# A change to a kernel

A Trainium2 kernel in raw Bass. Each change is traced through the code before it is run; then its result is given, and at the end why.

## The inputs

From the reference program:

~~~python
D_MODEL = 2048
BATCH = 1
SEQ = 256
DEPTH = 2
PLE_DIM = 256
POOL_EXPAND = 2
E_POOL = POOL_EXPAND * D_MODEL
POOL_WINDOWS = (2, 4, 8, 16)
N_POOL_GROUPS = len(POOL_WINDOWS)
G_POOL = E_POOL // N_POOL_GROUPS
N_HEADS = D_MODEL // 128
Q_RANK = 512
KV_RANK = 512
NOPE_DIM = 128
ROPE_DIM = 64
V_DIM = 128
QK_DIM = NOPE_DIM + ROPE_DIM
E_MLA = N_HEADS * V_DIM
ROPE_THETA = 10000.0
Q_BLOCK = 128
SM_SCALE = QK_DIM ** -0.5
NEG_INF = -1e30
EPS = 1e-6
N_POOL_LAYERS = (DEPTH + 1) // 2
N_MLA_LAYERS = DEPTH // 2
MLA_IN_DIM = Q_RANK + KV_RANK + ROPE_DIM + E_MLA
DEPTH_2 = 1
MEM_LEN = 256
HEAD_DIM = 64
A_WIDTH = 3 * D_MODEL // 8
A_HEADS = A_WIDTH // HEAD_DIM
A_PATTERNS = ((128, 1), (512, 4), (2048, 16))
B_WIDTH = D_MODEL // 4
B_HEADS = B_WIDTH // HEAD_DIM
BLOCK_Q = 128
C_HEADS = 4
C_VW = 3 * D_MODEL // 8
C_DV = C_VW // C_HEADS
C_DK = C_DV // 2
C_KW = C_HEADS * C_DK
C_GATE_RANK = 16
C_GATE_TAU = 16.0
C_CHUNK = 64
MIX_WIDTH = A_WIDTH + B_WIDTH + C_VW
def setup_inputs(seed=0):
    out = dict(first_inputs(seed))
    for name, value in second_inputs(seed + 1).items():
        if name != "x":
            out[name + "_2"] = value
    return out
def setup_inputs(seed=0):
    import zlib
    import numpy as np
    out = dict(_drawn_inputs(seed))
    spreads = {}
    factors = {'pool_scale': 2.949,
     'mla_q_norm': 4.87,
     'mla_kv_norm': 3.716,
     'ple_norm': 8.0,
     'mem_norm_2': 8.0,
     'f_bias_2': 64.0,
     'c_gate_b_2': 7.554,
     'c_norm_2': 5.779,
     'norm_cross_2': 8.0,
     'conv_b_2': 38.233,
     'norm_ffn_2': 8.0}
    for name, (base, spread) in spreads.items():
        noise = np.random.default_rng([zlib.crc32(name.encode()), seed]).standard_normal(out[name].shape)
        drawn = base * np.exp(spread * noise) if base else spread * noise
        out[name] = __import__('jax').numpy.asarray(drawn.astype(out[name].dtype))
    for name, factor in factors.items():
        out[name] = (out[name] * factor).astype(out[name].dtype)
    return out
~~~

## The kernel

This version passes the check below. Parts that the changes do not touch are left out, as marked.

~~~python
import math
from collections import defaultdict
from contextlib import ExitStack, contextmanager
import numpy as np
import concourse.bass as bass
from concourse import mybir
F32, F32R, I32 = mybir.dt.float32, mybir.dt.float32r, mybir.dt.int32
ACT = mybir.ActivationFunctionType
ALU = mybir.AluOpType
AXX = mybir.AxisListType.X
D = 2048
T = 256
KT = D // 128
NCH = D // 512
# ... lines 15 to 31 left out
D_FF = 5504
FKT = D_FF // 128
BUCKETS, MAX_DIST = 32, 2048
# ... lines 35 to 43 left out
assert Z_FL == 8 * ZW and 12 * ZW <= Z_W - 16
# ... lines 45 to 54 stand in the diff
HEAD_UNITS = {c: UNITS_END["uq"] + sum(8 if kind == "gate" else 2 for kind, _ in HEAD_CHUNKS[:n + 1]) for n, c in enumerate(HEAD_CHUNKS)}
STEP_UNITS = [3, 3] + [2, 3] * 6 + [0] * 4
# ... lines 57 to 73 left out
    for _, name, row in GAINS:
# ... lines 75 to 85 left out
def shape_constants():
# ... lines 87 to 95 left out
    half = BUCKETS // 2
# ... lines 97 to 118 left out
class Tally:
    def __init__(self):
        self.n, self.reg, self.per = defaultdict(int), None, {}
    def at(self, name, k=0):
        v = self.n.get(name, 0) + k
        return self.reg * self.per[name] + v if self.reg is not None and self.per.get(name) else v
    def add(self, name, k=1):
        self.n[name] = self.n.get(name, 0) + k
    @contextmanager
    def loop(self, reg, turns, **per):
        begin = dict(self.n)
        self.reg, self.per = reg, per
        yield
        got = {k: v - begin.get(k, 0) for k, v in self.n.items() if v != begin.get(k, 0)}
        assert got == {k: v for k, v in per.items() if v}, f"loop counts {got}, said {per}"
        for k, v in got.items():
# ... lines 135 to 148 stand in the diff
    sems = {}
    def S(name):
        if name not in sems:
            sems[name] = ctx.enter_context(nc.semaphore(name))
        return sems[name]
    base = (nc.sbuf_base + 63) // 64 * 64
    limit = nc.sbuf_usable_end
    def at(name, off, shape, dt=F32):
        size = int(np.prod(shape[1:])) * 4
        assert base + off + size <= limit, (name, base + off + size - limit)
        return nc.alloc_sbuf_tensor_at(name, shape, dt, offset=base + off)[:]
    pos = [0]
    def fixed(name, shape, dt=F32):
# ... lines 162 to 164 left out
    raw = fixed("raw", [128, RAW, 1024])
    w_hi = fixed("w_hi", [128, RING, 1024], F32R)
    w_lo = fixed("w_lo", [128, RING, 1024], F32R)
# ... lines 168 to 171 left out
    junk = fixed("junk", [128, 512])
    sums = fixed("square_sums", [128, 16, 2, 4])
    ms = fixed("mean_square", [128, 16, 2])
    rt = fixed("root", [128, 16, 2])
    rstd = fixed("rstd", [128, 16, 2])
# ... lines 177 to 179 left out
    def arena(name, off, shape, dt=F32):
        return at(name, A0 + off, shape, dt)
# ... lines 182 to 202 left out
    pgain = arena("post_gain", 98304, [128, D])
    sig = arena("ple_gate", 106496, [128, 2, 2, 512])
    pfeat = arena("ple_features", 116736, [128, 2, T])
# ... lines 206 to 293 left out
    fy = arena("ffn_y", 32768, [128, FKT, T])
# ... lines 295 to 298 left out
    diag, fones = junk[:, 0:256].rearrange("p (t n) -> p t n", n=128), junk[:, 256:384]
# ... lines 300 to 306 stand in the diff
    def TB(b):
        return ps[:, 4 + b, :]
# ... lines 309 to 324 left out
    w_up, w_down = weights(a["w_up_2"][0]), weights(a["w_down_2"][0])
# ... lines 326 to 328 left out
    X_PIECES = [0, 2, 4, 8, 12, 16]
# ... lines 330 to 334 left out
    def products(eng, linear, more=0):
        eng.wait_ge(S("w_used"), UNITS_END[linear] + RING + more)
# ... lines 337 to 353 left out
    def chunk_out(eng, linear, c, of=4):
        n = CHUNKS_END[linear] - of + c
        eng.wait_ge(S(f"mm_free{n % 2}"), n // 2 + 2)
# ... lines 357 to 364 left out
    block = ctx.enter_context(nc.Block())
    @block.sync
    def _(sp):
# ... lines 368 to 377 left out
        def chunk(w, nkt, col, width=512):
            for kts in units_of(nkt, width):
                unit(w[:, kts[0]:kts[-1] + 1, bass.ds(col, width)], kts, width)
        def load(dst, src, sem):
            sp.dma_start(dst, src).then_inc(S(sem), 16)
# ... lines 383 to 410 left out
        with sp.Fori(0, 2) as g, t.loop(g, 2, unit=32):
# ... lines 412 to 426 left out
        for kind, c in HEAD_CHUNKS:
# ... lines 428 to 446 left out
        with sp.Fori(0, 10) as g, t.loop(g, 10, unit=16):
            chunk(w_up, KT, g * 512 + D_FF)
# ... lines 449 to 461 stand in the diff
        t = Tally()
        pe.sem_inc(S("w_used"), RING)
# ... lines 464 to 469 left out
        def to_bank(src, f0, tiles=2):
# ... lines 471 to 476 left out
        def xpose(src, nkt, ready=None):
# ... lines 478 to 481 left out
        def last_banks(n):
            total = t.n["bank"]
            def ready(k):
                if k % 2 == 0:
# ... lines 486 to 501 stand in the diff
                    if ready:
                        ready(k)
                    wh = w_hi[:, slot, n * width:(n + 1) * width]
                    wl = w_lo[:, slot, n * width:(n + 1) * width]
                    for tt in range(2):
                        tok = slice(tt * 128, tt * 128 + 128)
                        dst = MM(s, tt)[:, 0:width]
                        pe.matmul(dst, xhi[:, k, tok], wh, start=k == units[0][0], stop=False)
                        pe.matmul(dst, xhi[:, k, tok], wl, start=False, stop=False)
                        last = pe.matmul(dst, xlo[:, k, tok], wh, start=False, stop=k == units[-1][-1])
                last.then_inc(S("w_used"), 1)
                t.add("unit")
# ... lines 514 to 539 stand in the diff
                pass
        def feature_units(xs, nkt, banks, width=512, ready=None, first=True, halved=False):
            s = t.n.get("chunk", 0) % 2 if first else 1 - t.n.get("chunk", 0) % 2
            pe.wait_ge(S(f"mm_free{s}"), t.at(f"set{s}", 1))
            units = units_of(nkt, width)
            for kts in units:
                slot = t.n.get("unit", 0) % RING
                if not halved or kts[0]:
                    pe.wait_ge(S("w_lo"), t.at("unit", RAW + 1))
                for n, k in enumerate(kts):
# ... lines 550 to 552 left out
                    if halved and k == 1:
                        pe.wait_ge(S("w_lo"), t.at("unit", RAW + 1))
                    if ready:
                        ready(k)
                    for j in range(width // 128):
                        cols = slice(n * width + j * 128, n * width + j * 128 + 128)
# ... lines 559 to 569 left out
        def feature_pairs(xhi, xlo, nkt, width=512, ready=None):
            for _ in pair_units(xhi, xlo, nkt, width, ready):
                pass
        def pair_units(xhi, xlo, nkt, width=512, ready=None):
            s = t.n.get("chunk", 0) % 2
            pe.wait_ge(S(f"mm_free{s}"), t.at(f"set{s}", 1))
            units = units_of(nkt, width)
            for kts in units:
                slot = t.n.get("unit", 0) % RING
                pe.wait_ge(S("w_lo"), t.at("unit", RAW + 1))
                for n, k in enumerate(kts):
                    if ready:
                        ready(k)
                    for j in range(width // 128):
                        cols = slice(n * width + j * 128, n * width + j * 128 + 128)
# ... lines 585 to 595 left out
        def first_chunk(src, source_ready=None, width=512, banks_ready=None, run=chunk, early=0):
# ... lines 597 to 623 left out
        def linear(src, source_ready=None, banks_ready=None, early=0, last=None):
# ... lines 625 to 627 left out
        def columns(xhi=xh, xlo=xl, nkt=KT, turns=2, ready=None, width=512):
# ... lines 629 to 631 left out
        def split_ready(name, before=0):
            return lambda k: pe.wait_ge(S(name), before + k // 2 + 1) if k % 2 == 0 else None
        ready = lambda k: pe.wait_ge(S("x_split"), k // 2 + 1) if k % 2 == 0 and k else None
# ... lines 635 to 658 left out
        def pool_group(pooled, first=False):
# ... lines 660 to 669 left out
        for _ in range(10):
            pe.matmul(ps[:, 7, 0:128], onesq, onesq, start=True, stop=True)
        pool_group(pooled_ready(1), True)
        with pe.Fori(0, WB - 1) as g, t.loop(g, WB - 1, unit=UNITS_POOL, chunk=6, set0=3, set1=3):
            pool_group(pooled_ready(g * 2 + 3))
        pe.wait_ge(S("ident_in"), 16)
# ... lines 676 to 682 stand in the diff
                    if n == 0:
                        pooled = CHUNKS_END["pool"] - 1
                        pe.wait_ge(S(f"mm_free{pooled % 2}"), pooled // 2 + 2)
# ... lines 686 to 699 left out
        chunk(qlh, qll, 4, ready=q_banks[0])
# ... lines 701 to 707 left out
        for tt in range(2):
            last = pe.transpose(TB(b)[0:64, tt * 128:tt * 128 + 128], kpe[:, tt, :], ident)
        last.then_inc(S("t_full"), 1)
        for _ in range(3):
# ... lines 712 to 748 left out
        def mla_heads():
            S_BANK, P_BANK, O_BANK = (TB((t.n["bank"] + b) % 4) for b in range(1, 4))
# ... lines 751 to 785 left out
        for _ in out_units:
            pass
        for _ in range(NCH - 1):
# ... lines 789 to 796 left out
        chunk(xh, xl, KT, ready=keys_ready)
# ... lines 798 to 805 left out
        for u, _ in enumerate(z_units([8])):
# ... lines 807 to 812 left out
        for u, _ in enumerate(z_units([9])):
# ... lines 814 to 844 left out
        for u, _ in enumerate(z_units([10])):
# ... lines 846 to 869 left out
        for u, _ in enumerate(z_units([2])):
# ... lines 871 to 885 left out
        for _ in z_units([3]):
# ... lines 887 to 1010 left out
        chunk(xh, xl, KT, ready=key_turns)
        chunk(xh, xl, KT, ready=early_turns(h, lambda g: chunk_out(pe, "out2", g // 2), 6))
        first_chunk(h, lambda g: chunk_out(pe, "out2", g // 2), early=6)
        def cross_heads():
            values = chunk_units(xmh, xml, KT, ready=split_ready("mem_split", KT // 2))
            T_BANK, S_BANK, P_BANK, O_BANK = TB(0), (TB(1), TB(2)), (TB(3), TB(0)), (TB(1), TB(2))
# ... lines 1017 to 1076 left out
        for units in first_two:
            next(units)
        for units in first_two:
# ... lines 1080 to 1082 left out
        for u, _ in enumerate(chunk_units(xh[:, 12:16], xl[:, 12:16], 4)):
# ... lines 1084 to 1097 left out
        feature_chunk(xhl, KT, 1, ready=rstd_row)
        pe.wait_ge(S("ffn_row_read"), 1)
        with pe.Fori(0, 9) as g, t.loop(g, 9, unit=16, chunk=2, set0=1, set1=1):
            feature_chunk(xhl, KT, 0)
# ... lines 1102 to 1113 stand in the diff
        def hi(k):
            for _ in range(k):
                u = t.n.get("unit", 0)
                if t.reg is not None or u < TOTAL_UNITS:
                    slot = u % RAW
# ... lines 1119 to 1126 stand in the diff
            s = t.n.get("chunk", 0) % 2
            t.add("chunk")
            act.wait_ge(S("w_used"), t.at("unit", RING - LEAD))
            return s
        def skip(units):
            hi(units)
            t.add("chunk")
        def xpose_hi(dst, nkt, g0=None):
            for g in range(nkt // 2):
# ... lines 1136 to 1139 left out
                else:
                    for k in range(2):
                        last = act.activation(dst[:, 2 * g + k, :], bank[:, k * 256:k * 256 + 256], ACT.Copy,
                                              scale=gain[:, g0 + 2 * g + k:g0 + 2 * g + k + 1])
                last.then_inc(S("x_hi"), 1)
                t.add("bank")
        def square(src, dst, scale=1.0, width=512):
            if t.n.get("junk"):
                act.wait_ge(S("junk_written"), t.at("junk"))
# ... lines 1149 to 1198 left out
        def read_out(s, dst, func=ACT.Copy, scale=None, width=512):
# ... lines 1200 to 1210 left out
        def split_hi(dst, src, g, g0, gains=gain):
# ... lines 1212 to 1241 left out
        def lo_part_out(banks, dst=part, nt=4):
# ... lines 1243 to 1253 left out
        def y_hi(n):
            k = slice(Y_PIECES[n], Y_PIECES[n + 1])
            act.activation(yh[:, k, :], y32[:, k, :], ACT.Copy).then_inc(S("y_hi"), 1)
# ... lines 1257 to 1311 left out
        def layer_end(n, slot, next_groups):
            root(slot)
            for c in range(NCH):
                if c:
                    s = chunk(1)
                else:
                    s = t.n["chunk"] % 2
                    t.add("chunk")
                    act.wait_ge(S("w_used"), t.at("unit", RING - LEAD + 1))
# ... lines 1321 to 1326 left out
            for c in range(NCH):
                s = first_chunk(GAIN[f"ple{n}"], h, slot + 1, early=2) if c == 0 else chunk(8) if c < 3 else chunk_with(next_groups)
# ... lines 1329 to 1335 stand in the diff
        for c in range(NCH):
# ... lines 1337 to 1346 left out
        for tt in range(2):
            last = latent(s, tt, 0, MIN_W, 0, 4, 0)
        last.then_inc(S(f"mm_free{s}"), 1)
        s = chunk(8)
        more = Q_RANK - MIN_W
        for tt in range(2):
            latent(s, tt, 0, more, MIN_W, 4, 1)
            last = latent(s, tt, more, MIN_W, Q_RANK, 5, 0)
        last.then_inc(S(f"mm_free{s}"), 1)
# ... lines 1356 to 1361 left out
        for tt in range(2):
# ... lines 1363 to 1365 left out
        for tt in range(2):
# ... lines 1367 to 1617 left out
        def cross_heads():
            S_BANK, P_BANK, O_BANK = (TB(1), TB(2)), (TB(3), TB(0)), (TB(1), TB(2))
# ... lines 1620 to 1671 left out
        with act.Fori(0, 9) as g, t.loop(g, 9, unit=16, chunk=2, conv=1, part=2):
# ... lines 1673 to 1678 left out
        def square_out(c):
# ... lines 1680 to 1688 stand in the diff
            hi(2)
        hi(1)
# ... lines 1691 to 1713 stand in the diff
            act.wait_ge(S("last_added"), tt + 1)
            square(h[:, tt, 1536:2048], sums[:, 12, tt, 3:4])
            act.wait_ge(S("junk_written"), t.at("junk"))
            act.sem_inc(S("last_sums"), 1)
            act.wait_ge(S("last_mean_square"), tt + 1)
            act.activation(rt[:, 12, tt:tt + 1], ms[:, 12, tt:tt + 1], ACT.Sqrt).then_inc(S("last_root"), 1)
# ... lines 1720 to 1726 stand in the diff
        t = Tally()
        dve.sem_inc(S("w_lo"), RAW)
        for name in ("mm_free0", "mm_free1", "t_free0", "t_free1", "t_free2", "t_free3"):
            dve.sem_inc(S(name), 1)
        dve.sem_inc(S("gated"), 2)
        dve.sem_inc(S("part_free"), 1)
        dve.sem_inc(S("at_done"), 4)
        dve.sem_inc(S("at_PTE"), 4)
# ... lines 1735 to 1738 left out
        def lo(k):
            for _ in range(k):
# ... lines 1741 to 1748 stand in the diff
            lo(units)
            s = t.n.get("chunk", 0) % 2
            t.add("chunk")
            dve.wait_ge(S("w_used"), t.at("unit", RING - LEAD))
            return s
        def skip(units):
            lo(units)
            t.add("chunk")
        def xpose_lo(dst, hi_part, nkt, g0=None):
# ... lines 1758 to 1788 left out
        def first_chunk(g0=None, slot=None, between=None, features=None, sem=None, early=0, begun=0):
            ahead = 0 if begun else 2
# ... lines 1791 to 1805 left out
        def mean(slot, width, cols=NCH):
# ... lines 1807 to 1812 left out
        def norm(slot, width=D):
# ... lines 1814 to 1816 left out
        def split_lo(dst, hi_part, src, g, g0, sem, gains=gain):
# ... lines 1818 to 1823 left out
        def step(ins):
            ins.then_inc(S("dve_chain"), 1)
            t.add("chain")
        def stepped():
            dve.wait_ge(S("dve_chain"), t.at("chain"))
# ... lines 1829 to 1921 left out
        def y_lo(n):
            k = slice(Y_PIECES[n], Y_PIECES[n + 1])
            dve.wait_ge(S("y_hi"), n + 1)
            dve.tensor_tensor(yl[:, k, :], y32[:, k, :], yh[:, k, :].bitcast(F32), ALU.subtract).then_inc(S("y_lo"), 1)
# ... lines 1926 to 1998 left out
        def layer_end(n, slot, mixer, *next_groups):
# ... lines 2000 to 2002 left out
            def update(c):
                cols = slice(c * 512, c * 512 + 512)
                if n + c == 0:
                    dve.wait_ge(S("h_in"), 32)
                dve.wait_ge(S("post_gained"), 4 * n + c + 1)
# ... lines 2008 to 2014 stand in the diff
            for c in range(2):
                skip(1)
# ... lines 2017 to 2022 left out
            for c in range(NCH):
# ... lines 2024 to 2029 left out
                dve.wait_ge(S("w_used"), t.at("unit", RING - LEAD))
                k = t.n["chunk"] - 1
                dve.wait_ge(S(f"mm_free{k % 2}"), k // 2 + 2)
# ... lines 2033 to 2039 left out
        def add_gated(c):
            for tt in range(2):
                hc = h[:, tt, c * 512:(c + 1) * 512]
# ... lines 2043 to 2091 left out
        for tt in range(2):
# ... lines 2093 to 2107 left out
            dve.tensor_tensor(xl[:, k, :], TB(t.n["bank"] % 4).rearrange("p (k n) -> p k n", n=T), xh[:, k, :].bitcast(F32), ALU.subtract)\
               .then_inc(S("out_pair"), 1)
            t.add("xh")
        def mla_heads():
            S_BANK, O_BANK = (TB((t.n["bank"] + b) % 4) for b in (1, 3))
# ... lines 2113 to 2296 left out
        def hybrid_heads():
            T_BANK, S_BANK, O_BANK = TB(0), TB(1), TB(3)
# ... lines 2299 to 2344 left out
        def add_chunk(s, col):
            for tt in range(2):
                hc = h[:, tt, bass.ds(col, 512)]
                last = dve.tensor_tensor(hc, hc, MM(s, tt), ALU.add)
            last.then_inc(S(f"mm_free{s}"), 1)
# ... lines 2350 to 2359 left out
        def cross_heads():
            S_BANK, O_BANK = (TB(1), TB(2)), (TB(1), TB(2))
# ... lines 2362 to 2406 left out
        for tt in range(2):
# ... lines 2408 to 2418 left out
        def conv(nt, tile):
# ... lines 2420 to 2433 left out
            dve.sem_inc(S("conv_done"), 1)
# ... lines 2435 to 2438 left out
        def up_sum(dst, banks, nt):
# ... lines 2440 to 2444 left out
            dve.sem_inc(S(f"mm_free{s}"), 1)
        def gate_sum(nt):
            up_sum(fgr, 0, nt)
            dve.sem_inc(S("part_free"), 1)
        def y_out(nt, tile):
            dve.tensor_tensor(fy[:, bass.ds(tile, nt), :], fcv[:, 0:nt, :], fpart[:, 0:nt, :], ALU.mult).then_inc(S("y_pairs"), 1)
            t.add("pair")
            dve.wait_ge(S("y_pairs"), t.at("pair"))
# ... lines 2453 to 2459 stand in the diff
        silu_by_rstd(4)
# ... lines 2461 to 2466 left out
        with dve.Fori(0, 8) as g, t.loop(g, 8, unit=16, chunk=2, chain=7, conv=1, pair=1, part=2):
# ... lines 2468 to 2489 left out
        y_lo(2)
        lo(2)
        gate_sum(3)
# ... lines 2493 to 2519 stand in the diff
            dve.wait_ge(S("last_root"), tt + 1)
            dve.reciprocal(rstd[:, 12, tt:tt + 1], rt[:, 12, tt:tt + 1]).then_inc(S("last_rstd"), 1)
# ... lines 2522 to 2532 stand in the diff
        t = Tally()
        def load(dst, src, sem):
            pool.dma_start(dst, src).then_inc(S(sem), 16)
        def layer_end(n):
            if n == 0:
# ... lines 2538 to 2545 stand in the diff
                    load(memf, a["mem_features"], "mem_in")
                    load(memt, tokens(a["mem_2"][0]), "mem_in")
                cols = slice(c * 512, c * 512 + 512)
# ... lines 2549 to 2552 left out
        load(edge.rearrange("p w n -> p (w n)"), a["c_edge"].broadcast_to([128, 64]), "edge_in")
        load(gain[:, KT:], a["gain_columns"][:, KT:], "gains_in")
        load(ident, a["c_ident"], "ident_in")
# ... lines 2556 to 2569 stand in the diff
        pool.memset(glt, 1.0).then_inc(S("ones_set"), 1)
        load(relone, a["c_rel"], "rel_tables")
# ... lines 2572 to 2586 left out
        for tt in range(2):
# ... lines 2588 to 2597 left out
        pool.wait_ge(S("mix_T"), len(OUT_ORDER) + 1)
        load(memf2, a["mem_features"], "mem_again")
# ... lines 2600 to 2610 stand in the diff
        "mla_w_uq", "mla_w_ukv", "mla_w_out", "ple_w_gate", "ple_w_proj", "mem_2",
# ... lines 2612 to 2627 left out
~~~

## The check

Each version is built for the chip and then run in the instruction-level simulator with its race detector on. The run must end, and the outputs must be finite and agree with the reference within bounds. A version can fail by a data race, a semaphore race, a deadlock, NaN or inf, wrong values, a read of memory that it has not written, or a refusal by the build. The simulator fills memory that was never written with NaN and refuses most reads of bytes that still belong to an earlier tile. The race detector takes semaphore waits and drains, with what follows from them, as order. Queue order serves between TensorE's matmuls and transposes, except in the row-tile case below; on another engine it does not order a compute instruction's write after an earlier compute instruction's read, whatever the distance. It also counts as data races, when nothing orders them, two engines on one PSUM bank and 32-partition quadrant, reads included; two matmuls from different row tiles of one tiling mode into one bank and quadrant; and two Pool instructions in which different Q7 cores both read or both write the same 16 partitions, the cores being counted from each operand's start partition. A wait on an engine's compute instruction covers its earlier compute instructions. Most reads of SBUF or PSUM bytes last written under another tensor's name are refused, padding included.

## Change 1, to the kernel above

~~~diff
--- before.py
+++ after.py
@@ -45,10 +45,38 @@
 RAW, RING, LEAD = 8, 4, 3
 LINEARS = [("pool", 160, 24), ("pool_out", 64, 4), ("proj0", 4, 4), ("gate0", 32, 4), ("mla_in", 24, 3), ("uq", 12, 6),
            ("heads", 48, 12), ("mla_out", 32, 4), ("proj1", 4, 4), ("gate1", 32, 4), ("ckv", 8, 1), ("z", 104, 13),
-           ("out2", 32, 4), ("cq", 8, 1), ("cv", 8, 1), ("co", 8, 4), ("up", 176, 22), ("down", 96, 4)]
+           ("out2", 32, 4), ("cq", 8, 1), ("cv", 8, 1), ("co", 8, 4), ("up", 176, 22), ("down", 90, 4)]
 UNITS_END = {n: sum(u for _, u, _ in LINEARS[:k + 1]) for k, (n, _, _) in enumerate(LINEARS)}
 CHUNKS_END = {n: sum(c for _, _, c in LINEARS[:k + 1]) for k, (n, _, _) in enumerate(LINEARS)}
 TOTAL_UNITS = UNITS_END["down"]
+QUADS = [24, 28, 32]
+DOWN_WHOLE = [tuple(range(k, min(k + 2, 43))) for k in (*range(0, 24, 2), 36, 38, 40, 42)]
+DOWN_ENDING = DOWN_WHOLE[:13] + [(k,) for k in range(38, 43)]
+PLAIN = [[("plain", c, kts) for kts in (DOWN_ENDING if c == NCH - 1 else DOWN_WHOLE)] for c in range(NCH)]
+QUAD = [("quad", n, QUADS[n]) for n in range(3)]
+DOWN = [PLAIN[0][:11] + QUAD[:1] + PLAIN[1][:6] + QUAD[1:2] + PLAIN[1][6:12] + QUAD[2:] + PLAIN[1][12:] + PLAIN[0][11:],
+        PLAIN[2][:6] + QUAD[:1] + PLAIN[2][6:13] + QUAD[1:2] + PLAIN[3][:6] + QUAD[2:] + PLAIN[2][13:] + PLAIN[3][6:]]
+def down_tables():
+    loads, released = [], list(range(UNITS_END["up"]))
+    products, quads_end, plain_end = UNITS_END["up"], [], {}
+    for p, steps in enumerate(DOWN):
+        for kind, c, kts in steps:
+            if kind == "plain":
+                loads.append((kts, c))
+                released.append(products)
+                products += 1
+                plain_end[c] = products
+            else:
+                j1, j2 = (kts, kts + 1), (kts + 2, kts + 3)
+                loads += [(j1, 2 * p), (j1, 2 * p + 1), (j2, 2 * p + 1), (j2, 2 * p)]
+                released += [products + 3, products + 3, products + 5, products + 6]
+                products += 7
+                last_quad = products
+        quads_end.append(last_quad)
+    return loads, released, products, quads_end, plain_end
+DOWN_LOADS, RELEASED, TOTAL_PRODUCTS, QUADS_END, PLAIN_END = down_tables()
+assert len(DOWN_LOADS) == TOTAL_UNITS - UNITS_END["up"]
+Y_ORDER = [0, 1, 2, 5, 3, 4]
 HEAD_CHUNKS = [("gate", 3), ("k", 0), ("v", 0), ("k", 1), ("gate", 4), ("v", 1), ("k", 2), ("gate", 5), ("v", 2),
                ("k", 3), ("v", 3), ("gate", 6)]
 BEFORE_HEADS = 3
@@ -135,14 +163,8 @@
             self.n[k] = begin.get(k, 0) + turns * v
         self.reg, self.per = None, {}
 def units_of(nkt, width=512):
-    if nkt == FKT:
-        return [(2 * u, 2 * u + 1) for u in range(19)] + [(k,) for k in range(38, 43)]
     per = 1024 // width if width < 256 else 2
     return [tuple(range(k, min(k + per, nkt))) for k in range(0, nkt, per)]
-def unit_columns(u, reg):
-    tiles = units_of(FKT)
-    single = reg is None and u >= UNITS_END["up"] and len(tiles[(u - UNITS_END["up"]) % len(tiles)]) == 1
-    return slice(0, 512 if single else 1024)
 def build(nc, a, out):
     ctx = ExitStack()
     ctx.enter_context(nc.allow_non_contiguous_dma(reason="narrow weight columns, vectors"))
@@ -300,7 +322,19 @@
     fyl = arena("ffn_y_lo", 32768, [128, FKT, T], F32R)
     fyh = arena("ffn_y_hi", 76800, [128, FKT, T], F32R)
     fgain = arena("final_gain", 0, [128, D])
-    fout = arena("final_out", 8192, [128, 2, D])
+    fsum = arena("ffn_y_sums", 8192, [128, 3, 3, 2, 128])
+    fsl = arena("ffn_y_sums_lo", 8192, [128, 3, 3, 2, 128], F32R)
+    fsh = arena("ffn_y_sums_hi", 17408, [128, 3, 3, 2, 128], F32R)
+    dsum = arena("down_sum", 120832, [128, 512])
+    y_s3, y_s2, y_s4 = (fsum[:, n] for n in range(3))
+    def y_blocks(j, tt):
+        return fy[:, QUADS[0]:QUADS[0] + 12, tt * 128:tt * 128 + 128].rearrange("p (q j k) n -> p q j k n", q=3, j=2)[:, :, j]
+    def down_set(c):
+        return (CHUNKS_END["up"] + c) % 2
+    def down_bank(c, tt):
+        return ps[:, 4 * (c // 2) + 2 * down_set(c) + tt, :]
+    def quad_banks(p):
+        return [ps[:, 4 * (1 - p) + n, :] for n in range(4)]
     ps = ctx.enter_context(nc.psum_tensor("ps", [128, 8, 512], F32))[:]
     def MM(s, tt):
         return ps[:, 2 * s + tt, :]
@@ -449,13 +483,17 @@
             chunk(w_up, KT, g * 512)
         chunk(w_up, KT, 5120 + D_FF, 384)
         chunk(w_up, KT, 5120, 384)
-        for c in range(NCH):
-            chunk(w_down, FKT, c * 512)
+        for kts, c in DOWN_LOADS:
+            u = t.n["unit"]
+            sp.wait_ge(S("w_lo"), RAW + RELEASED[u - RAW] + 1)
+            sp.dma_start(raw[:, u % RAW, 0:512 * len(kts)].rearrange("p (k n) -> p k n", n=512),
+                         w_down[:, kts[0]:kts[-1] + 1, c * 512:c * 512 + 512]).then_inc(S(f"raw_full{u % RAW}"), 16)
+            t.add("unit")
         assert t.n["unit"] == TOTAL_UNITS, t.n
         for tt in range(2):
             for n, (kind, c0) in enumerate(OUT_PIECES):
                 sp.wait_ge(S(f"final_{kind}_out"), 2 * tt + n // 2 + 1)
-                load(out[0, tt * 128:(tt + 1) * 128, c0:c0 + 512], fout[:, tt, c0:c0 + 512], "out_done")
+                load(out[0, tt * 128:(tt + 1) * 128, c0:c0 + 512], h[:, tt, c0:c0 + 512], "out_done")
         sp.wait_ge(S("out_done"), 16 * 2 * len(OUT_PIECES))
     @block.tensor
     def _(pe):
@@ -486,16 +524,16 @@
                     g = total - n + k // 2
                     pe.wait_ge(S(f"t_free{g % 4}"), g // 4 + 2)
             return ready
-        def chunk(xhi, xlo, nkt, width=512, ready=None, half=None):
-            for _ in chunk_units(xhi, xlo, nkt, width, ready, half=half):
+        def chunk(xhi, xlo, nkt, width=512, ready=None):
+            for _ in chunk_units(xhi, xlo, nkt, width, ready):
                 pass
-        def chunk_units(xhi, xlo, nkt, width=512, ready=None, order=None, first=True, half=None):
+        def chunk_units(xhi, xlo, nkt, width=512, ready=None, order=None, first=True):
             s = t.n.get("chunk", 0) % 2 if first else 1 - t.n["chunk"] % 2
             pe.wait_ge(S(f"mm_free{s}"), t.at(f"set{s}", 1))
             units = units_of(nkt, width)
             if order:
                 units = [units[g] for g in order]
-            for kts in units[:-RING] if half else units:
+            for kts in units:
                 slot = t.n.get("unit", 0) % RING
                 pe.wait_ge(S("w_lo"), t.at("unit", RAW + 1))
                 for n, k in enumerate(kts):
@@ -514,26 +552,6 @@
                 if kts is units[-1]:
                     t.add("chunk")
                     t.add(f"set{s}")
-                yield
-            if half:
-                for tt in range(2):
-                    tok = slice(tt * 128, tt * 128 + 128)
-                    dst = MM(s, tt)[:, 0:width]
-                    for m, (k,) in enumerate(units[-RING:]):
-                        slot = (t.n["unit"] + m) % RING
-                        wh, wl = w_hi[:, slot, 0:width], w_lo[:, slot, 0:width]
-                        if tt == 0:
-                            pe.wait_ge(S("w_lo"), t.at("unit", RAW + 1 + m))
-                        pe.matmul(dst, xhi[:, k, tok], wh, start=False, stop=False)
-                        pe.matmul(dst, xhi[:, k, tok], wl, start=False, stop=False)
-                        last = pe.matmul(dst, xlo[:, k, tok], wh, start=False, stop=k == units[-1][-1])
-                        if tt == 0 and k == units[-1][-1]:
-                            last.then_inc(S(half), 1)
-                        if tt == 1:
-                            last.then_inc(S("w_used"), 1)
-                t.add("unit", RING)
-                t.add("chunk")
-                t.add(f"set{s}")
                 yield
         def feature_chunk(xs, nkt, banks, width=512, ready=None):
             for _ in feature_units(xs, nkt, banks, width, ready):
@@ -676,7 +694,7 @@
         ready_ple = split_ready("p_split")
         columns(yh, yl, 32, ready=lambda k: pe.wait_ge(S("y_lo"), Y_PIECES.index(k) + 1) if k in Y_PIECES else None)
         def layer_end(n, ready_ple, last):
-            updated = lambda g: pe.wait_ge(S(f"h_post{n}"), g // 2 + 1)
+            updated = lambda g: pe.wait_ge(S("h_post"), 4 * n + g // 2 + 1)
             for c in range(NCH):
                 chunk(ph, pl, 2, ready=ready_ple if c == 0 else None)
                 if c == 2:
@@ -1102,12 +1120,89 @@
             feature_chunk(xhl, KT, 1)
         feature_chunk(xhl, KT, 0, 384)
         feature_chunk(xhl, KT, 1, 384)
-        def y_ready(k):
-            if k % 8 == 0:
-                pe.wait_ge(S("fy_lo"), k // 8 + 1)
-        for c in range(NCH):
-            chunk(fyh, fyl, FKT, ready=None if c else y_ready, half="down_half" if c == NCH - 1 else None)
-        assert t.n["unit"] == TOTAL_UNITS and t.n["chunk"] == CHUNKS_END["down"], t.n
+        t.add("product", t.n["unit"])
+        def weight_slot(ahead=0):
+            slot = (t.n["product"] + ahead) % RING
+            pe.wait_ge(S("w_lo"), RAW + t.n["product"] + ahead + 1)
+            return w_hi[:, slot], w_lo[:, slot]
+        def times(dst, yh_, yl_, wh, wl, first, final):
+            pe.matmul(dst, yh_, wh, start=first, stop=False)
+            pe.matmul(dst, yh_, wl, start=False, stop=False)
+            return pe.matmul(dst, yl_, wh, start=False, stop=final)
+        def down_pair(p):
+            begun, quads = set(), 0
+            def begins(bank):
+                new = bank not in begun
+                begun.add(bank)
+                return new
+            def y_ready(k):
+                if p == 0 and ("y", k // 8) not in begun:
+                    begun.add(("y", k // 8))
+                    pe.wait_ge(S("fy_lo"), Y_ORDER.index(k // 8) + 1)
+            def plain(c, kts):
+                y_ready(kts[0])
+                wh, wl = weight_slot()
+                for n, k in enumerate(kts):
+                    cols = slice(n * 512, n * 512 + 512)
+                    for tt in range(2):
+                        tok = slice(tt * 128, tt * 128 + 128)
+                        last = times(down_bank(c, tt), fyh[:, k, tok], fyl[:, k, tok], wh[:, cols], wl[:, cols],
+                                     begins((c, tt)), k == FKT - 1)
+                last.then_inc(S("w_used"), 1)
+                t.add("product")
+            def block(dst, name, yh_, yl_, final=False):
+                wh, wl = weight_slot()
+                for n in range(2):
+                    cols = slice(n * 512, n * 512 + 512)
+                    last = times(dst, yh_[:, n], yl_[:, n], wh[:, cols], wl[:, cols], begins(name) if n == 0 else False, final and n == 1)
+                last.then_inc(S("w_used"), 1)
+                t.add("product")
+            def quad(q, k, final):
+                e1, e5, e6, e7 = quad_banks(p)
+                c = 2 * p
+                y1, y2 = slice(k, k + 2), slice(k + 2, k + 4)
+                t0, t1 = slice(0, 128), slice(128, 256)
+                block(e1, "e1", fyh[:, y1, t0], fyl[:, y1, t0], final)
+                block(down_bank(c + 1, 0), (c + 1, 0), fsh[:, 2, q], fsl[:, 2, q])
+                block(e5, "e5", fyh[:, y1, t1], fyl[:, y1, t1], final)
+                block(e7, "e7", fsh[:, 0, q], fsl[:, 0, q], final)
+                block(down_bank(c, 0), (c, 0), fyh[:, y2, t0], fyl[:, y2, t0])
+                block(e6, "e6", fsh[:, 1, q], fsl[:, 1, q], final)
+                block(down_bank(c, 1), (c, 1), fyh[:, y2, t1], fyl[:, y2, t1])
+            def ending(c):
+                for tt in range(2):
+                    tok = slice(tt * 128, tt * 128 + 128)
+                    for m, k in enumerate(range(FKT - RING, FKT)):
+                        wh, wl = weight_slot(m) if tt == 0 else (w_hi[:, (t.n["product"] + m) % RING], w_lo[:, (t.n["product"] + m) % RING])
+                        last = times(down_bank(c, tt), fyh[:, k, tok], fyl[:, k, tok], wh[:, 0:512], wl[:, 0:512], False, k == FKT - 1)
+                        if tt == 0 and k == FKT - 1:
+                            last.then_inc(S("down_half"), 1)
+                        if tt == 1:
+                            last.then_inc(S("w_used"), 1)
+                t.add("product", RING)
+            if p == 0:
+                s = down_set(0)
+                pe.wait_ge(S(f"mm_free{s}"), t.at(f"set{s}", 1))
+            else:
+                pe.wait_ge(S("quads_read"), 1)
+            for kind, c, kts in DOWN[p] if p == 0 else DOWN[p][:-RING]:
+                if kind == "plain":
+                    plain(c, kts)
+                else:
+                    if c == 0:
+                        for s in range(2):
+                            pe.wait_ge(S(f"mm_free{s}"), t.at(f"set{s}", 1))
+                        if p == 0:
+                            pe.wait_ge(S("fy_lo"), len(Y_ORDER) + 1)
+                    quad(c, kts, c == len(QUADS) - 1)
+            if p == 1:
+                ending(NCH - 1)
+            t.add("chunk", 2)
+            t.add("set0")
+            t.add("set1")
+        for p in range(2):
+            down_pair(p)
+        assert t.n["product"] == TOTAL_PRODUCTS and t.n["chunk"] == CHUNKS_END["down"], t.n
     @block.scalar
     def _(act):
         t = Tally()
@@ -1119,8 +1214,7 @@
                     full = 16 * (u // RAW + 1)
                     act.wait_ge(S(f"raw_full{slot}"), t.reg * (t.per["unit"] * 16 // RAW) + full if t.reg is not None else full)
                     act.wait_ge(S("w_used"), t.at("unit", 1))
-                    cols = unit_columns(u, t.reg)
-                    act.activation(w_hi[:, u % RING, cols], raw[:, slot, cols], ACT.Copy).then_inc(S("w_hi"), 1)
+                    act.activation(w_hi[:, u % RING, :], raw[:, slot, :], ACT.Copy).then_inc(S("w_hi"), 1)
                 t.add("unit")
         def chunk(units):
             hi(units)
@@ -1329,7 +1423,7 @@
                 act.wait_ge(S("gated"), 4 * n + c + 1)
                 read_out(s, lambda tt: sig[:, c % 2, tt, :], ACT.Sigmoid, scale=slot + 1)
         def split_p(n):
-            act.wait_ge(S(f"ple_in{n}"), 16)
+            act.wait_ge(S("ple_in"), 16 * (n + 1))
             act.activation(ph, pfeat, ACT.Copy).then_inc(S("x_hi"), 1)
         act.wait_ge(S("gains_in"), 16)
         split_p(0)
@@ -1680,9 +1774,14 @@
             chunk_out(act, "down", c)
             for tt in range(2):
                 square(h[:, tt, c * 512:(c + 1) * 512], sums[:, 12, tt, c:c + 1])
+            act.wait_ge(S("junk_written"), t.at("junk"))
+            act.sem_inc(S("squared_out"), 1)
         def y_hi(n):
             k = slice(8 * n, min(8 * n + 8, FKT))
-            act.wait_ge(S("y_pairs"), 2 * n + 2 if n < 4 else 11)
+            if n in (3, 4):
+                act.wait_ge(S("y_pairs"), 15)
+            else:
+                act.wait_ge(S("y_pairs"), 2 * n + 2 if n < 4 else 11)
             act.activation(fyh[:, k, :], fy[:, k, :], ACT.Copy).then_inc(S("fy_hi"), 1)
         for n in range(2):
             y_hi(n)
@@ -1691,23 +1790,61 @@
         silu_conv(4)
         hi(3)
         lo_part_out(1, fpart)
-        for n in range(2, 4):
-            y_hi(n)
-            hi(2)
-        hi(4)
+        y_hi(2)
+        hi(8)
         lo_part_out(0, fpart[:, 0:3, :], 3)
         hi(5)
         silu_conv(3)
         hi(3)
         lo_part_out(1, fpart[:, 0:3, :], 3)
         hi(2)
-        y_hi(4)
+        y_hi(5)
         hi(1)
-        y_hi(5)
-        for c in range(NCH):
-            skip(len(units_of(FKT)) - (0 if c else 3))
-            if c:
-                square_out(c - 1)
+        t.add("product", t.n["unit"])
+        def product_hi(src):
+            p = t.n["product"]
+            act.wait_ge(S("w_used"), p + 1)
+            cols = src.shape[-1]
+            act.activation(w_hi[:, p % RING, 0:cols], src, ACT.Copy).then_inc(S("w_hi"), 1)
+            t.add("product")
+        def loaded(n, cols=1024):
+            u = t.n["unit"] + n
+            act.wait_ge(S(f"raw_full{u % RAW}"), 16 * (u // RAW + 1))
+            return raw[:, u % RAW, 0:cols]
+        def summed(n, k):
+            act.wait_ge(S("w_sums"), t.n["w_sums"] + k)
+            return raw[:, (t.n["unit"] + n) % RAW, :]
+        def down_hi(kind, kts):
+            if kind == "plain":
+                product_hi(loaded(0, 512 * len(kts)))
+                t.add("unit")
+            else:
+                product_hi(loaded(0))
+                product_hi(loaded(2))
+                product_hi(summed(0, 1))
+                product_hi(summed(1, 2))
+                product_hi(loaded(3))
+                product_hi(summed(2, 3))
+                product_hi(summed(3, 4))
+                t.add("unit", 4)
+                t.add("w_sums", 4)
+        for n, (kind, _, kts) in enumerate(DOWN[0]):
+            if n >= 4:
+                down_hi(kind, kts)
+            if n == 6:
+                y_hi(3)
+            if n == 7:
+                y_hi(4)
+            if n == 8:
+                act.activation(fsh, fsum, ACT.Copy).then_inc(S("fy_hi"), 1)
+        for n, (kind, _, kts) in enumerate(DOWN[1]):
+            down_hi(kind, kts)
+            if n == 8:
+                square_out(1)
+            if n == 9:
+                square_out(0)
+            if n == 33:
+                square_out(2)
         act.activation(rt[:, 13, :], ms[:, 11, :], ACT.Sqrt)
         act.wait_ge(S("final_gained"), NCH - 1)
         for tt in range(2):
@@ -1720,7 +1857,7 @@
             act.wait_ge(S("last_rstd"), tt + 1)
             for kind, c0 in OUT_PIECES:
                 if kind == "gained":
-                    act.activation(fout[:, tt, c0:c0 + 512], fout[:, tt, c0:c0 + 512], ACT.Copy, scale=rstd[:, 12, tt:tt + 1])\
+                    act.activation(h[:, tt, c0:c0 + 512], h[:, tt, c0:c0 + 512], ACT.Copy, scale=rstd[:, 12, tt:tt + 1])\
                        .then_inc(S("final_gained_out"), 1)
     @block.vector
     def _(dve):
@@ -1741,8 +1878,7 @@
                 u = t.n.get("unit", 0)
                 if t.reg is not None or u < TOTAL_UNITS:
                     dve.wait_ge(S("w_hi"), t.at("unit", 1))
-                    cols = unit_columns(u, t.reg)
-                    dve.tensor_tensor(w_lo[:, u % RING, cols], raw[:, u % RAW, cols], w_hi[:, u % RING, cols].bitcast(F32), ALU.subtract)\
+                    dve.tensor_tensor(w_lo[:, u % RING, :], raw[:, u % RAW, :], w_hi[:, u % RING, :].bitcast(F32), ALU.subtract)\
                        .then_inc(S("w_lo"), 1)
                 t.add("unit")
         def chunk(units):
@@ -2008,7 +2144,7 @@
                 for tt in range(2):
                     last = dve.scalar_tensor_tensor(h[:, tt, cols], outt[:, tt, cols], rstd[:, slot, tt:tt + 1], h[:, tt, cols],
                                                     ALU.mult, ALU.add)
-                last.then_inc(S(f"h_post{n}"), 1)
+                last.then_inc(S("h_post"), 1)
             update(0)
             skip(1)
             update(1)
@@ -2453,7 +2589,7 @@
             dve.sem_inc(S("part_free"), 1)
         def y_lo(n):
             k = slice(8 * n, min(8 * n + 8, FKT))
-            dve.wait_ge(S("fy_hi"), n + 1)
+            dve.wait_ge(S("fy_hi"), Y_ORDER.index(n) + 1)
             dve.tensor_tensor(fyl[:, k, :], fy[:, k, :], fyh[:, k, :].bitcast(F32), ALU.subtract).then_inc(S("fy_lo"), 1)
         conv(4, 0)
         lo(1)
@@ -2493,27 +2629,116 @@
         lo(1)
         conv(3, 40)
         lo(2)
-        y_lo(3)
         silu_by_rstd(3)
         lo(2)
         up_sum(fpart, 1, 3)
         y_out(3, 40)
         lo(2)
-        y_lo(4)
+        y_lo(5)
         lo(1)
-        y_lo(5)
-        for c in range(NCH - 1):
-            add_chunk(chunk(len(units_of(FKT)) - (0 if c else 3)), c * 512)
-        lo(len(units_of(FKT)))
-        cols, s = slice(1536, 2048), t.n["chunk"] % 2
+        t.add("product", t.n["unit"])
+        def product_lo(src):
+            p = t.n["product"]
+            cols = src.shape[-1]
+            dve.wait_ge(S("w_hi"), p + 1)
+            dve.tensor_tensor(w_lo[:, p % RING, 0:cols], src, w_hi[:, p % RING, 0:cols].bitcast(F32), ALU.subtract).then_inc(S("w_lo"), 1)
+            t.add("product")
+        def quad_lo():
+            u = t.n["unit"]
+            b11, b12, b22, b21 = (raw[:, (u + n) % RAW, :] for n in range(4))
+            product_lo(b11)
+            dve.wait_ge(S(f"raw_full{(u + 1) % RAW}"), 16 * ((u + 1) // RAW + 1))
+            dve.tensor_tensor(b11, b12, b11, ALU.subtract).then_inc(S("w_sums"), 1)
+            product_lo(b22)
+            dve.tensor_tensor(b12, b22, b12, ALU.subtract).then_inc(S("w_sums"), 1)
+            product_lo(b11)
+            dve.tensor_tensor(b22, b22, b11, ALU.subtract).then_inc(S("w_sums"), 1)
+            product_lo(b12)
+            product_lo(b21)
+            dve.wait_ge(S("w_sums"), t.n["w_sums"] + 3)
+            dve.tensor_tensor(b21, b21, b22, ALU.subtract).then_inc(S("w_sums"), 1)
+            product_lo(b22)
+            product_lo(b21)
+            t.add("unit", 4)
+            t.add("w_sums", 4)
+        def down_lo(kind, kts):
+            if kind == "plain":
+                product_lo(raw[:, t.n["unit"] % RAW, 0:512 * len(kts)])
+                t.add("unit")
+            else:
+                quad_lo()
+        def y_sums(n):
+            if n == 0:
+                products(dve, "up")
+                dve.tensor_tensor(y_s3, y_blocks(0, 0), y_blocks(0, 1), ALU.subtract).then_inc(S("y_pairs"), 1)
+                dve.tensor_tensor(y_blocks(0, 1), y_blocks(0, 1), y_blocks(1, 1), ALU.add).then_inc(S("y_pairs"), 1)
+            else:
+                dve.wait_ge(S("y_pairs"), 13)
+                dve.tensor_tensor(y_s2, y_blocks(0, 1), y_blocks(0, 0), ALU.subtract).then_inc(S("y_pairs"), 1)
+                dve.wait_ge(S("y_pairs"), 14)
+                dve.tensor_tensor(y_s4, y_blocks(1, 0), y_s2, ALU.subtract).then_inc(S("y_pairs"), 1)
+        def quads_out(p, n):
+            e1, e5, e6, e7 = quad_banks(p)
+            h1, h2 = ([h[:, tt, c * 512:c * 512 + 512] for c in (2 * p, 2 * p + 1)] for tt in range(2))
+            if n == 0:
+                dve.wait_ge(S("w_used"), RING + QUADS_END[p])
+                step(dve.tensor_copy(dsum, e1))
+                dve.tensor_tensor(h1[0], h1[0], e1, ALU.add)
+                stepped()
+                step(dve.tensor_tensor(dsum, dsum, e6, ALU.add))
+            elif n == 1:
+                stepped()
+                step(dve.tensor_tensor(h2[0], h2[0], dsum, ALU.add))
+                step(dve.tensor_tensor(dsum, dsum, e5, ALU.add))
+            elif n == 2:
+                stepped()
+                dve.tensor_tensor(h1[1], h1[1], dsum, ALU.add)
+                step(dve.tensor_tensor(h2[1], h2[1], dsum, ALU.add))
+            else:
+                stepped()
+                dve.tensor_tensor(h2[0], h2[0], e7, ALU.add)
+                dve.tensor_tensor(h2[1], h2[1], e7, ALU.add).then_inc(S("quads_read"), 1)
+        def down_out(c):
+            dve.wait_ge(S("quads_read"), c // 2 + 1)
+            dve.wait_ge(S("w_used"), RING + PLAIN_END[c])
+            for tt in range(2):
+                hc = h[:, tt, c * 512:c * 512 + 512]
+                last = dve.tensor_tensor(hc, hc, down_bank(c, tt), ALU.add)
+            last.then_inc(S(f"mm_free{down_set(c)}"), 1)
+        for n, (kind, _, kts) in enumerate(DOWN[0]):
+            if n >= 4:
+                down_lo(kind, kts)
+            if n in (4, 5):
+                y_sums(n - 4)
+            if n == 6:
+                y_lo(3)
+            if n == 7:
+                y_lo(4)
+            if n == 8:
+                dve.wait_ge(S("fy_hi"), len(Y_ORDER) + 1)
+                dve.tensor_tensor(fsl, fsum, fsh.bitcast(F32), ALU.subtract).then_inc(S("fy_lo"), 1)
+            if 29 <= n <= 32:
+                quads_out(0, n - 29)
+            if n == 33:
+                down_out(1)
+        for n, (kind, _, kts) in enumerate(DOWN[1]):
+            down_lo(kind, kts)
+            if n == 3:
+                down_out(0)
+            if 25 <= n <= 28:
+                quads_out(1, n - 25)
+            if n == 30:
+                down_out(2)
+        t.add("chunk", 3)
+        cols = slice(1536, 2048)
         dve.wait_ge(S("final_gain_in"), 16)
         dve.wait_ge(S("final_gained"), NCH - 1)
         for tt in range(2):
             if tt == 0:
                 dve.wait_ge(S("down_half"), 1)
             else:
-                products(dve, "down")
-            dve.tensor_tensor(h[:, tt, cols], h[:, tt, cols], MM(s, tt), ALU.add).then_inc(S("last_added"), 1)
+                dve.wait_ge(S("w_used"), RING + TOTAL_PRODUCTS)
+            dve.tensor_tensor(h[:, tt, cols], h[:, tt, cols], down_bank(NCH - 1, tt), ALU.add).then_inc(S("last_added"), 1)
             dve.wait_ge(S("last_sums"), tt + 1)
             link(dve.reduce_sum(ms[:, 12, tt:tt + 1], sums[:, 12, tt:tt + 1, :], AXX))
             dve.tensor_scalar(ms[:, 12, tt:tt + 1], ms[:, 12, tt:tt + 1], 1.0 / D, EPS, ALU.mult, ALU.add).then_inc(S("last_mean_square"), 1)
@@ -2522,11 +2747,11 @@
             dve.wait_ge(S("last_rstd"), tt + 1)
             for kind, c0 in OUT_PIECES:
                 if kind == "added":
-                    dst = fout[:, tt, c0:c0 + 512]
+                    dst = h[:, tt, c0:c0 + 512]
                     if c0 < 1536:
                         last = dve.tensor_scalar(dst, dst, rstd[:, 12, tt:tt + 1], None, ALU.mult)
                     else:
-                        last = dve.scalar_tensor_tensor(dst, h[:, tt, cols], rstd[:, 12, tt:tt + 1], fgain[:, cols], ALU.mult, ALU.mult)
+                        last = dve.scalar_tensor_tensor(dst, dst, rstd[:, 12, tt:tt + 1], fgain[:, cols], ALU.mult, ALU.mult)
                     last.then_inc(S("final_added_out"), 1)
     @block.gpsimd
     def _(pool):
@@ -2538,8 +2763,8 @@
                 products(pool, "pool", 8)
             else:
                 heads_done(pool, "a")
-            load(pgain, a["post_norm"][n:n + 1, :].broadcast_to([128, D]), f"post_gain_in{n}")
-            pool.wait_ge(S(f"post_gain_in{n}"), 16)
+            load(pgain, a["post_norm"][n:n + 1, :].broadcast_to([128, D]), "post_gain_in")
+            pool.wait_ge(S("post_gain_in"), 16 * (n + 1))
             for c in range(NCH):
                 chunk_out(pool, ("pool_out", "mla_out")[n], c)
                 if n == 1 and c == 0:
@@ -2556,14 +2781,14 @@
         load(causal, a["c_causal"], "causal_in")
         load(posi, a["positions"].rearrange("o (t p) -> p (o t)", p=128), "pos_in")
         load(freqs, a["c_freq"].broadcast_to([128, 32]), "pos_in")
-        load(pfeat, a["p_features"][0], "ple_in0")
+        load(pfeat, a["p_features"][0], "ple_in")
         pool.wait_ge(S("x_squared"), 1)
         for tt in range(2):
             load(h[:, tt, :], a["x"][0, tt * 128:(tt + 1) * 128, :], "h_in")
         layer_end(0)
         products(pool, "proj0")
         heads_done(pool, "a")
-        load(pfeat, a["p_features"][1], "ple_in1")
+        load(pfeat, a["p_features"][1], "ple_in")
         layer_end(1)
         gated(pool, 1)
         pool.memset(reltab, 1.0).then_inc(S("ones_set"), 1)
@@ -2600,11 +2825,11 @@
         products(pool, "up")
         load(fgain, a["norm_final_2"].unsqueeze(0).broadcast_to([128, D]), "final_gain_in")
         pool.wait_ge(S("final_gain_in"), 16)
-        for c in range(NCH - 1):
-            chunk_out(pool, "down", c)
+        for n, c in enumerate((1, 0, 2)):
+            pool.wait_ge(S("squared_out"), n + 1)
             cols = slice(c * 512, c * 512 + 512)
             for tt in range(2):
-                last = pool.tensor_tensor(fout[:, tt, cols], h[:, tt, cols], fgain[:, cols], ALU.mult)
+                last = pool.tensor_tensor(h[:, tt, cols], h[:, tt, cols], fgain[:, cols], ALU.mult)
             last.then_inc(S("final_gained"), 1)
     ctx.close()
 _INS = ["x", "positions", "post_norm", "pool_w_in", "pool_w_group", "pool_w_out", "mla_w_in",
~~~

### Trace

1. Hunks in order.
- Tables: `down` goes from 96 to 90 units; `DOWN`, `DOWN_LOADS`, `RELEASED`, `QUADS_END` and `PLAIN_END` are added.
- `units_of` and `unit_columns` lose their single-tile cases.
- Arena: `fsum`/`fsl` at 8192, `fsh` at 17408, `dsum` at 120832; `fout` goes, and output is formed in `h`.
- sync: loads follow `DOWN_LOADS`, gated by `w_lo`.
- tensor: `half` goes; `down_pair` with `plain`, `quad`, `ending`; banks 0-7.
- scalar: whole-slot `hi`; `product_hi`, `down_hi`, reordered `y_hi`, `squared_out`.
- vector: `product_lo`, `quad_lo`, `y_sums`, `quads_out`, `down_out`; semaphores `w_sums`, `quads_read`.
- gpsimd and others: `h_post`, `ple_in`, `post_gain_in` are merged; the final gain works in place on `h`.

2. Table counts. `DOWN_WHOLE` has 12 + 4 = 16 entries and `DOWN_ENDING` 13 + 5 = 18. Plain units are 3 × 16 + 18 = 66; six quads of four loads give 24. The sum is 90, as `("down", 90, 4)` says. Products are 66 + 42 = 108. `DOWN[0]` has 35 steps and `DOWN[1]` 37, so the indices 33 used later exist.

3. Is the seven-product algebra right? PE forms A11·B11 in e1, S4·B22 in column c+1 row 0, S1·T1 in e5, S3·T3 in e7, A12·B21, S2·T2 in e6, and A22 with the seventh weight. Vector makes b11 = B12−B11, b12 = B22−B12, b22 = B22−T1, b21 = B21−T2, which is minus T4. The scalar order `loaded(0)`, `loaded(2)`, `summed(0,1)`, `summed(1,2)`, `loaded(3)`, `summed(2,3)`, `summed(3,4)` matches PE. `quads_out` adds e1 to C11, e1+e6+e7 to C21, e1+e6+e5 to C12, and all four to C22. This is Winograd's form, so the values are right if the ordering holds.

4. PSUM banks. `CHUNKS_END["up"]` is 115, so `down_set` is 1, 0, 1, 0. Columns 0 to 3 use banks 2-3, 0-1, 6-7, 4-5. Quad banks are 4-7 for p = 0 and 0-3 for p = 1. PE in p = 1 starts after `pe.wait_ge(S("quads_read"), 1)`, which comes after the reads of banks 4-7. Its quads wait both `mm_free` counts, raised by `down_out(1)` and `down_out(0)`. These uses are ordered.

5. Start flags. Under the Trainium skill's PSUM page, `first_mm` clears a whole bank on the quadrants written, so two groups open at once in one bank and quadrant may not both use it. Every accumulator here has its own bank, and `begins` sets `start` once per bank per p. `ending` uses `False`, and its banks were begun earlier: row 0 of column 3 by the first quad, row 1 by the plain products of column 3. That closes accumulation.

6. The y sums. At `n == 4` of `DOWN[0]` Vector runs
`dve.tensor_tensor(y_s3, y_blocks(0, 0), y_blocks(0, 1), ALU.subtract)`
and immediately
`dve.tensor_tensor(y_blocks(0, 1), y_blocks(0, 1), y_blocks(1, 1), ALU.add)`.
The first reads `y_blocks(0, 1)`, tiles 24-25, 28-29, 32-33, tokens 128-255. The second overwrites exactly those bytes. Does anything stand between? `products(dve, "up")` comes before both. The first does `then_inc(S("y_pairs"), 1)`, but the next wait on that semaphore, `dve.wait_ge(S("y_pairs"), 13)`, is in the later `y_sums(1)`. So the write follows the read by Vector queue order only, and the check does not count that as order. The second instruction's own read of the same bytes does not help. This stays open as a fault.

7. Do the next sums have their waits? 11 pairs plus 2 gives 13, waited before S2; 14 before S4; 15 on scalar before `y_hi(3)`. Those cover read-after-write. None lies inside the pair of step 6.

8. `quad_lo`. `product_lo(b11)` reads raw b11; the next wait is `raw_full` of the second load, a DMA count. Then `dve.tensor_tensor(b11, b12, b11, ALU.subtract)` overwrites b11. The scalar read of b11 is covered by the `w_hi` wait, but Vector's own read in `product_lo` is not: no wait on `w_lo` follows on Vector. For b12, T1 reads it and T3 overwrites it; between them only `product_lo(b22)` waits `w_hi` for product two, which scalar makes from `loaded(2)` without waiting `w_sums`. That is the same kind of gap. By contrast T2's read of T1 is covered: `product_lo(b11)` waits `w_hi`, and scalar had waited `w_sums`.

9. `quads_out`, n = 1. After `stepped()`, `step(dve.tensor_tensor(h2[0], h2[0], dsum, ALU.add))` reads `dsum`, and the next line writes `dsum`, with no `stepped()` between. The increment of the first is waited only in n = 2. Third instance. In n = 0 the copy and the second write are separated by `stepped()`.

10. Does the Vector page supply an order? The Trainium skill's VectorE page describes a drain after each op, but calls it a start-to-start gap and not a data-visibility fence, and says an op that is not held may start earlier. The race detector counts explicit drains and waits, and none is written here. Queue order cannot close step 6.

11. Prefetch. The scalar and vector loops skip steps 0-3, which needs four units of `down` already split. The old first call `chunk(24 - 3)` waits `w_used` at unit + 1, that is used ≥ unit − 3. To cover 24 products it needs a prefill of six, and the visible `hi`/`lo` counts before it do not change. With six, 86 further units would overrun 90 and wait on a `raw_full` never raised. Some counts are in lines left out, so this is a second, later suspicion and not the verdict.

12. Final output. Pool multiplies `h` after `squared_out`, which scalar raises after waiting `junk_written`, so the squares have been read. Order 1, 0, 2 agrees with `square_out(1)`, `(0)`, `(2)`. `final_gained` reaches 3 before the scaling. Closed.

13. Merged semaphores: `post_gain_in` at 16(n+1) and `ple_in` likewise. Each first load is waited before the second is issued, so the counts do not mix.

14. Ranking. The unordered overwrite of `y_blocks(0, 1)` lies on every schedule and is the first of the write-after-read gaps in steps 6, 8 and 9. The possible overrun in step 11 would bite later. The forecast is that the detector will report a data race in SBUF.

Verdict before the run: it fails with a data race (chance of passing: 14 in 100).

### Result

The version deadlocked.

~~~text
DeadlockException: Deadlock detected!
simulate(): machine quiescent with 7 timeline(s) still parked — deadlock:
  The program has branches, so an instruction said to be still to come may never run.
  Core 0: ACT is stuck at I-16074 (EventSemaphore, just before kernel.py:1808): raw_full6 (Sem113) is 1680 and must be >= 1696. Everything found on this core that adds to it has run; SP I-2287 (DMACopy, kernel.py:489) is the last in program order.
  Core 0: DVE is stuck at I-19502 (TensorTensor, kernel.py:2644): w_hi (Sem192) is 864 and must be >= 865. ACT I-16075 (Activation, kernel.py:1808) would add 1, but comes 1 instruction after I-16074, where ACT is stuck; 1 more instruction would add to it.
  Core 0: SP is stuck at I-2303 (DMACopy, kernel.py:416): final_gained_out (Sem117) is 0 and must be >= 1. ACT I-16089 (Activation, kernel.py:1860) would add 1, but comes 10 instructions after I-16074, where ACT is stuck; 3 more instructions would add to it.
  Core 0: PL is stuck at I-19655 (EventSemaphore, just after kernel.py:2832): barrier_Pool_Activation_PE_DVE_SP_gather (Sem96) is 1 and must be >= 4. SP I-19652 (Drain, just after kernel.py:416) would add 1, but comes 9 instructions after I-2303, where SP is stuck; 2 more instructions would add to it.
  Core 0: PE is stuck at I-19649 (EventSemaphore, just after kernel.py:1131): barrier_Pool_Activation_PE_DVE_SP_release (Sem97) is 0 and must be >= 1. PL I-19656 (EventSemaphore) would add 4, but comes 1 instruction after I-19655, where PL is stuck.
~~~

## Trying a fix

Step 11 found this overrun: six units are prefilled, four steps skipped. ACT seeks unit 846 on raw_full6: 105 loads give 1680, 1696 needs another. ACT's and DVE's 865th product exceeds w_hi's 864. Both loops must skip six steps, which also realigns the quads; prefill placement stays.

~~~diff
--- before.py
+++ after.py
@@ -1830,5 +1830,5 @@
                 t.add("w_sums", 4)
         for n, (kind, _, kts) in enumerate(DOWN[0]):
-            if n >= 4:
+            if n >= 6:
                 down_hi(kind, kts)
             if n == 6:
@@ -2707,5 +2707,5 @@
             last.then_inc(S(f"mm_free{down_set(c)}"), 1)
         for n, (kind, _, kts) in enumerate(DOWN[0]):
-            if n >= 4:
+            if n >= 6:
                 down_lo(kind, kts)
             if n in (4, 5):
~~~

After 762 prefilled units, 84 loads and 102 products remain, ending at 846 and 864, so both engines finish and each quad meets its own four loads. The y sums now run before step 6, still ahead of their readers. The likeliest second fault is a Vector write after an unwaited read, in y_sums, quad_lo or quads_out, which keeps the forecast moderate. Chance of passing: 62 in 100.

The patched version passed the check.

The pass confirms both guards: the six prepared units and the later steps end at the last load, and each quad meets its own data. It cures the fault and gives up only Vector's interleaving of two products with the y sums. "After 762 prefilled units" should read six prefilled, with the count at 762. The race that the forecast thought likeliest was not reported; the patched version was not run on a chip.

## Why change 1 failed

A wait for at least a count ends only if enough increments exist. That follows from the semaphore waits in the code. Before the change, `hi` and `lo` guarded each unit with `u < TOTAL_UNITS`, so counts that ran past the end did no work and waited for nothing. `down_hi` and `down_lo` have no such guard, so the steps that they run must cover exactly the units not yet prepared. A chip would hang too, since by the code's own arithmetic no instruction raises that semaphore any further.

The trace in hindsight. Step 11 held the cause, but set it aside as "a second, later suspicion". The printed lines carried it. The old first chunk of down, `len(units_of(FKT)) - 3`, waited `w_used` at `unit` + `RING - LEAD`, which covers all 24 units only with at least six prepared. Against that, `if n >= 4:` is two short, on every schedule. Part of the preparing stands in left-out lines, so the printed code gives only "at least six". The pass makes it exactly six: with fewer, the patched loops would end before the last product that the tensor engine waits for, and with more they would again run past the last load.

Step 14 put the gaps of steps 6, 8 and 9 first. The patched version keeps all of them, and its run reports no race. Each of these overwrites also reads the bytes that it overwrites, so step 6's sentence that this own read "does not help" is not borne out by the pass. This sits badly with the check's stated rule on queue order, and which rule spared them is not shown. The pass does not settle the chip.

Step 3 called the values right if ordering held, without asking whether step and unit stay aligned. In the failing loops the first quad, index 11 of `DOWN[0]`, was taken at unit 769 although its loads begin at 767, so wrong values were likely before the stop.

To carry over. When a table-driven loop takes over from a loop that prepared units ahead, count the units already prepared on each engine and compare them with the steps that the new loop skips; then check that the last unit index has a load.
